# A change to a kernel

A Trainium2 kernel in Tile. Each change is traced through the code before it is run; then its result is given, and at the end why.

## The inputs

From the reference program:

~~~python
D_MODEL = 1024
BATCH = 1
SEQ = 512
DEPTH = 2
CHUNK = 64
N_META = 16
N_HEADS_A = 8
HEAD_DIM = 64
D_A = N_HEADS_A * HEAD_DIM
N_IDX_HEADS = 8
IDX_DIM = HEAD_DIM
TOPK_MAX = 256
POOL_WINDOWS = (2, 4, 8, 16)
N_POOL_GROUPS = len(POOL_WINDOWS)
D_B = D_MODEL // 2
POOL_GROUP_DIM = D_B // N_POOL_GROUPS
Q_BLOCK = 128
ROPE_THETA = 10000.0
EPS = 1e-6
NEG_INF = -1e30
IN_WIDTHS = (D_A, HEAD_DIM, HEAD_DIM, D_A, D_B, D_B, N_IDX_HEADS * IDX_DIM, IDX_DIM, N_IDX_HEADS, 2 * D_MODEL)
D_IN = sum(IN_WIDTHS)
kernel_name = 'hybrid_dsa_pool_gated_block'
_drawn_inputs = setup_inputs
def setup_inputs(seed: int = 0) -> dict:
    key = jax.random.key(seed)
    ks = jax.random.split(key, 12)
    def nrm(k, shape, scale):
        return scale * jax.random.normal(k, shape, jnp.float32)
    return {
        'x': nrm(ks[0], (BATCH, SEQ, D_MODEL), 1.0),
        'meta_tokens': nrm(ks[1], (N_META, D_MODEL), 1.0),
        'norm_gain': 1.0 + nrm(ks[2], (DEPTH, D_MODEL), 0.05),
        'w_in': nrm(ks[3], (DEPTH, D_MODEL, D_IN), D_MODEL ** -0.5),
        'q_norm_gain': 1.0 + nrm(ks[4], (DEPTH, HEAD_DIM), 0.05),
        'k_norm_gain': 1.0 + nrm(ks[5], (DEPTH, HEAD_DIM), 0.05),
        'pool_w': nrm(ks[6], (DEPTH, N_POOL_GROUPS, POOL_GROUP_DIM, POOL_GROUP_DIM), POOL_GROUP_DIM ** -0.5),
        'pool_b': nrm(ks[7], (DEPTH, D_B), 0.02),
        'pool_scale': 1.0 + nrm(ks[8], (DEPTH, D_B), 0.1),
        'w_branch_a': nrm(ks[9], (DEPTH, D_A, D_MODEL), D_A ** -0.5),
        'w_branch_b': nrm(ks[10], (DEPTH, D_B, D_MODEL), D_B ** -0.5),
        'w_out': nrm(ks[11], (DEPTH, D_MODEL, D_MODEL), D_MODEL ** -0.5),
    }
def setup_inputs(seed=0):
    import zlib
    import numpy as np
    out = dict(_drawn_inputs(seed))
    spreads = {}
    factors = {'q_norm_gain': 8.0, 'k_norm_gain': 8.0, 'pool_b': 6.016}
    for name, (base, spread) in spreads.items():
        noise = np.random.default_rng([zlib.crc32(name.encode()), seed]).standard_normal(out[name].shape)
        drawn = base * np.exp(spread * noise) if base else spread * noise
        out[name] = jnp.asarray(drawn.astype(out[name].dtype))
    for name, factor in factors.items():
        out[name] = (out[name] * factor).astype(out[name].dtype)
    return out
~~~

## The kernel

This version passes the check below. Parts that the changes do not touch are left out, as marked.

~~~python
from collections import deque
from contextlib import ExitStack, nullcontext
import concourse.bass as bass
import concourse.tile as tile
from concourse import mybir
from concourse._compat import with_exitstack
F32 = mybir.dt.float32
F32R = mybir.dt.float32r
AF = mybir.ActivationFunctionType
OP = mybir.AluOpType
AX = mybir.AxisListType
D = 1024
KT = D // 128
T = 528
NM = 16
# ... lines 16 to 22 left out
HB = 272
NCOL = 968
LB = 6
PB = 4
# ... lines 27 to 41 left out
LEAD = 5
# ... lines 43 to 47 left out
HOME = ({(0, 3): (0, 1), (1, 0): (2, 3), (1, 1): (4, 5), (1, 2): (6, 7)}, {(0, mi): (2 * mi, 2 * mi + 1) for mi in range(4)})
# ... lines 49 to 54 left out
class Metered:
    def __init__(self, engine, cost):
        self.engine, self.cost, self.us = engine, cost, 0.0
    def __getattr__(self, name):
        fn = getattr(self.engine, name)
        def call(*a, **k):
            self.us += self.cost(name, *a)
            return fn(*a, **k)
# ... lines 63 to 75 left out
def dve_cost(name, out, a=None, *rest):
# ... lines 77 to 80 left out
    return {"match_replace": 0.13, "tensor_tensor_reduce": 0.18}.get(name, 0.07) + n * each
@with_exitstack
def tile_block(ctx: ExitStack, tc: tile.TileContext, x, meta, w_in, pool_w, w_a, w_b, w_out, rows, hgain, c_tab, out):
    nc = tc.nc
    act, gp = nc.scalar, nc.gpsimd
    pe, dve = Metered(nc.tensor, pe_cost), Metered(nc.vector, dve_cost)
    one = ctx.enter_context(tc.tile_pool(name="one", bufs=1))
    wpool = ctx.enter_context(tc.tile_pool(name="wpool", bufs=2))
    tmp = ctx.enter_context(tc.tile_pool(name="tmp", bufs=2))
# ... lines 90 to 101 left out
    for l in range(2):
# ... lines 103 to 105 left out
        chunks.append([(wi[:, :, 2176:2432], 0)])
        plain.add(len(chunks))
        chunks.append([(wi[:, :, 512:640], 0), (wi[:, :, 2688:2816], 128)])
# ... lines 109 to 123 left out
    W = {"load": 0, "prep": 0, "use": 0}
# ... lines 125 to 130 left out
        raws[c] = [wpool.tile(shape, F32, tag="raw", name="raw", bufs=4) for s in range(2)]
# ... lines 132 to 146 left out
    prep_q = deque()
    hold = [10 ** 6]
    popped = [0]
    progress = {}
    def prep_one():
        popped[0] += 1
        prep_q.popleft()()
    def w_tile():
        return wpool.tile([128, 1024], F32R, tag="w", name="w", bufs=8)
    def w_prep_enqueue(casts_first=False, after=None):
# ... lines 157 to 165 left out
        if c in mixed:
            prep_q.extend(mixed_prep(c))
            return
        if c in joint:
            prep_q.extend(joint_prep(c))
# ... lines 171 to 195 left out
        def minus(s):
            t = split(1)
            act.activation(t, raws[c][s], AF.Copy, scale=-1.0)
            gp.dma_start(t, raws[c][s], accum_op=OP.add)
        def plus(s):
            t = split(0)
            act.copy(t, raws[c][s])
            if s == 1:
                del raws[c]
                w_load()
                with tc.issue_after(added[0]):
                    first_sum(c + 1)
        def highs():
            with tc.issue_after(after) if after else nullcontext():
                high(0)
                high(1)
        if casts_first:
            prep_q.extend((highs, lambda: low(0), lambda: low(1)))
        elif c in by_dma:
            prep_q.extend((lambda: minus(0), lambda: minus(1), lambda: plus(0)))
            if c in metas:
                prep_q.append(lambda: meta_queries(metas[c], raws[c]))
            prep_q.append(lambda: plus(1))
        else:
            prep_q.extend((lambda: high(0), second, lambda: low(1)))
    def joint_prep(c):
# ... lines 222 to 226 left out
        def place(p, which):
            if not two:
                two.append(one.tile([128, 2, 1024], F32R, tag="D", name="wj"))
                two.append(one.tile([128, KT * T], F32R, tag="C", name="KI"))
                KI[0] = two[1][:, :2 * T].rearrange("p (s t) -> p s t", s=2)
            if which == 0 and p < 2:
                t = two[0][:, p]
            elif which == 0 or p == 0:
                i = 2 * T + 1024 * (p - 2 if which == 0 else 2)
# ... lines 236 to 238 left out
            t = t[:, :2 * (256 + KV)].rearrange("p (k e) -> p k e", k=2)
            (his, los)[which].extend(t[:, k] for k in range(2))
            return t
        def high(p):
            t = place(p, 0)
            for e, r in parts(p, 0):
                with tc.issue_after(squared[0]) if squared[0] else nullcontext():
                    act.copy(t[:, :, e], r)
            return t
        def low(p):
            t = place(p, 1)
            for e, r in parts(p, 0):
                dve.tensor_sub(t[:, :, e], r, f(hi[p][:, :, e]))
            if p == 3:
                del raws[c]
                w_load()
        hi = {}
        def step(highs, lows):
            for p in highs:
                hi[p] = high(p)
# ... lines 259 to 265 stand in the diff
        if c in mixed:
            with tc.issue_after(summed[0]) if summed[0] else nullcontext():
                summed[0] = gp.dma_start(raws[c][0][:, 1], raws[c][0][:, 0], accum_op=OP.add).ins
    def mixed_prep(c):
        r0, r1 = raws[c]
        blk = {"a11": r0[:, 0], "a21": r0[:, 1], "a12": r1[:, 0], "a22": r1[:, 1]}
        src = {"a11": "a11", "a12": "a12", "a22": "a22", "s3": "a21", "s2": "s2", "s1": "a11", "s4": "a12"}
        ops = ready[c]
        soon = c <= len(chunks) - 2
        def hi(n):
            t = w_tile().rearrange("p (s k e) -> p s k e", s=2, k=4)
            ops[n] = t
            with marked():
                act.copy(t[:, 0], blk[src[n]])
        def lo(n):
            if n in SOFT.get(c - len(chunks) // 2, ()):
                with marked():
                    act.activation(ops[n][:, 1], blk[src[n]], AF.Copy, scale=-1.0)
                gp.dma_start(ops[n][:, 1], blk[src[n]], accum_op=OP.add)
            else:
# ... lines 286 to 290 left out
        def i1():
# ... lines 292 to 295 left out
            gp.dma_start(blk["a12"], blk["s2"], accum_op=OP.add)
# ... lines 297 to 319 left out
            w_load()
        def counted(fn):
            def item():
                fn()
                progress[c] += 1
            return item
        progress[c] = 0
        return [counted(fn) for fn in (i0, i1, i2, i3, i4, i5, i6, i7, i8)]
    def flush_prep():
        while prep_q:
            prep_one()
    def chunk(ahead=True):
        flush_prep()
        c = W["use"]
        W["use"] += 1
        if ahead:
            w_prep_enqueue()
        return ready.pop(c)
    pend = deque()
# ... lines 339 to 346 stand in the diff
                try:
                    next(fill[0])
                    break
                except StopIteration:
                    fill.popleft()
    credit = [0.0]
    sel = deque()
    spare, seen, share = [0.0], [0.0, 0.0], [FULL]
    trickle = deque()
    def half_done():
        for _ in range(2):
            if trickle:
                trickle.popleft()()
        credit[0] += rate[0] / 2
        n = int(credit[0])
        credit[0] -= n
        pump(n)
    def group_done():
        count[0] += 1
        due = [p for p in pend if p[0] <= count[0]]
        for p in due:
            pend.remove(p)
# ... lines 369 to 371 left out
        if prep_q and hold[0]:
# ... lines 373 to 377 left out
        while spare[0] > 0 and sel:
# ... lines 379 to 385 left out
    def flush():
        while pend:
            pend.popleft()[1]()
    def drain():
        while fill:
# ... lines 391 to 410 left out
        ps = bank("d")
# ... lines 412 to 415 left out
    first, kv = w_place(), w_place()
# ... lines 417 to 420 left out
    for s in range(2):
        w_fetch(first, s)
# ... lines 423 to 437 left out
    RES = [one.tile([128, KT, T], F32, tag="R", name="res")]
    dram = ctx.enter_context(tc.tile_pool(name="dram", bufs=1, space=bass.MemoryType.DRAM))
    KK = one.tile([128, 2, T], F32R, name="KK")
    KI = {}
# ... lines 442 to 454 left out
    def sheet(n, name):
        if n > HB:
            return tmp.tile([128, 544], F32, tag="L", name=name, bufs=LB)
        return tmp.tile([128, HB], F32, tag="tt", name=name, bufs=6)
    def tables(l, keys):
        if keys:
            gk = tmp.tile([128, 64], F32, tag="gk", name="gk", bufs=1)
            gp.tensor_scalar(gk, gains[:, 1, l], -0.125, None, op0=OP.mult)
        g = gk if keys else gains[:, 0, l]
        def bc(g):
            return g[:, None, :].to_broadcast([128, 5, 64])
        def sw(g):
            return g.rearrange("p (a d) -> p a d", a=2)[:, None, ::-1, :].to_broadcast([128, 5, 2, 32])
        s4 = stab.rearrange("p t (a d) -> p t a d", a=2)
        gp.tensor_tensor(Cg, ctab, bc(g), op=OP.mult)
        gp.tensor_tensor(Sg.rearrange("p t (a d) -> p t a d", a=2), s4, sw(g), op=OP.mult)
    def inv_rms(o, i, eng=gp, more=None):
# ... lines 472 to 476 left out
        return gp.tensor_tensor(o, o, half, op=OP.pow).ins
    hhi = one.tile([128, KT, T], F32R, name="hhi")
    hlo = one.tile([128, KT, T], F32R, name="hlo")
    H = hhi, hlo
    NF = [None]
    NM = []
    def norm_half(l, hf, rstd, lag=1, pool=(1, 3, 5, 7), warm_up=False):
        a, n = (0, HB) if hf == 0 else (HB, T - HB)
        rb = bank("a")
        for t in ((0, 1, 2) if hf == 0 else (3, 4)):
# ... lines 487 to 492 left out
        if hf == 0:
            NF[0] = [one.tile([128, 4, T], F32, tag=tag, name="nf") for tag in ("Ahi", "Alo")]
        nf = [NF[0][k // 4][:, k % 4, a:a + n] for k in range(KT)]
        for k in range(KT + lag):
# ... lines 497 to 501 left out
            if k >= lag:
                j = k - lag
                (gp if j in pool else dve).tensor_sub(hlo[:, j, a:a + n], nf[j], f(hhi[:, j, a:a + n]))
        return end.ins
# ... lines 506 to 511 left out
    def meta_sum(ps, n, then):
        part = tmp.tile([128, HB], F32, tag="tt", name="part", bufs=6)
        act.copy(part[:, :n], ps[:, :n])
        def add():
            total = bank("a")
            pe.matmul(total[:16, :n], fold[:, :16], part[:, :n], start=True, stop=True)
            then(total)
        later(add, 1)
    def meta_queries(g, raw):
        ps = bank("v")
        by_columns(ps, 256, [(lambda k: NM[k // 4][:, k % 4, :], lambda k: raw[k // 4][:, k % 4, :])])
        dst = qm[:, 4 * g:4 * g + 4, :]
        later(lambda: meta_sum(ps, 256, lambda total: q_post(0, total, True, dst, g)), 1)
    def tok_group(t, w, mid=None, e=256):
        s, m = TOK[t]
        ps = bank("d")
        for h in H:
# ... lines 529 to 532 left out
            if mid:
                mid(h is hlo)
# ... lines 535 to 541 left out
    def plain_trio(raw, mid):
# ... lines 543 to 546 left out
        mid()
# ... lines 548 to 550 left out
        ps = bank("v" if t == 4 else "d")
# ... lines 552 to 557 left out
        ps = bank("d")
# ... lines 559 to 570 left out
    def kv_post(l, t, ps, near=False):
# ... lines 572 to 578 left out
        t1 = tmp.tile([128, HB], F32, tag="tt", name="t1", bufs=6)
        t2 = tmp.tile([128, HB], F32, tag="tt", name="t2", bufs=6)
        v1 = t1[:m, :128].rearrange("p (g d) -> p g d", g=2)
        for g, (C, S) in enumerate(((Cg, Sg), (ctab, stab))):
            dve.tensor_tensor(v1[:, g], p2[:, g], C[:m, t], op=OP.mult)
            dve.tensor_tensor(t2[:m, 64 * g:64 * g + 64].rearrange("p (a d) -> p a d", a=2),
                              p2[:, g].rearrange("p (a d) -> p a d", a=2)[:, ::-1, :],
                              S[:m, t].rearrange("p (a d) -> p a d", a=2), op=OP.mult)
        if t:
            act.activation(V[:, t - 1, :], ps[:, 64:128], AF.Copy, scale=0.5)
            act.activation(wab[:, t - 1], ps[:, 192:200], AF.Abs, scale=IDX_SCALE)
            act.activation(wsg[:, t - 1], ps[:, 192:200], AF.Sign, scale=-1.0 if t == 1 else 1.0)
        else:
            act.activation(VM, ps[:m, 64:128], AF.Copy, scale=0.5)
            def meta_values():
                rp = bank("a")
                pe.matmul(rp[:, :64], repl, VM, start=True, stop=True)
                vs = tmp.tile([128, HB], F32R, tag="tt", name="vs", bufs=6)
                act.copy(vs[:, :64], rp[:, :64])
                dve.tensor_sub(vs[:, 64:128], rp[:, :64], f(vs[:, :64]))
                for hh in range(2):
                    dve.tensor_scalar(BV[:, hh], f(vs[:, :64]), hm4[:, hh:hh + 1], None, op0=OP.mult)
# ... lines 601 to 607 stand in the diff
        def second():
            dve.tensor_scalar(t1[:m, :64], t1[:m, :64], rk[:m], None, op0=OP.mult)
            act.copy(k4[:, :, 0], b1)
        def third():
            dve.tensor_sub(k4[:, :, 1], b1, f(k4[:, :, 0]))
        def trans():
            tp = bank("a", F32R)
            for j in range(4):
                pe.transpose(tp[:, j * 128:j * 128 + m], ks[:m, j, :], identr[:m, :m])
            t4 = f(tp).rearrange("p (g j c) -> p g j c", g=2, j=2)
            act.copy(KK[:, :, s:s + m], t4[:, 0, :, :m])
            act.copy(KI[0][:, :, s:s + m], t4[:, 1, :, :m])
        for fn, n in zip((second, third, trans), KVN[t] if near else (1, 2, 4)):
            later(fn, n)
    def q_post(t, ps, normed, dst, g=0, near=False):
        s, m = TOK[t]
        p3 = ps[:m, :256].rearrange("p (h d) -> p h d", h=4)
        t1 = tmp.tile([128, HB], F32, tag="tt", name="t1", bufs=6)
        t2 = tmp.tile([128, HB], F32, tag="tt", name="t2", bufs=6)
        v1 = t1[:m, :256].rearrange("p (h d) -> p h d", h=4)
        C, S = (Cg[:m, t], Sg[:m, t]) if normed else (ctab[:m, t], stab[:m, t])
        dve.tensor_tensor(v1, p3, C[:, None, :].to_broadcast([m, 4, 64]), op=OP.mult)
        dve.tensor_tensor(t2[:m, :256].rearrange("p (h a d) -> p h a d", h=4, a=2), swapped(ps[:m, :256], 4),
                          S.rearrange("p (a d) -> p a d", a=2)[:, None, :, :].to_broadcast([m, 4, 2, 32]), op=OP.mult)
        if normed:
            sq = tmp.tile([128, HB], F32, tag="tt", name="sq", bufs=6)
            act.activation(sq[:m, :256], ps[:m, :256], AF.Square, scale=HD ** -0.5)
            ss = small(4, "ss4")
            rq = small(4, "rq")
        def norms():
            dve.tensor_reduce(ss[:m], sq[:m, :256].rearrange("p (h d) -> p h d", h=4), axis=AX.X, op=OP.add)
            inv_rms(rq[:m] if t == 0 else RQ[:, t - 1, 4 * g:4 * g + 4], ss[:m], gp if l else dve)
        if normed and t == 0:
            norms()
        added[0] = gp.tensor_tensor(t1[:m, :256], t1[:m, :256], t2[:m, :256], op=OP.add).ins
        if normed or near:
            qs = tmp.tile([128, 544], F32R, tag="L", name="qs", bufs=LB)[:, :512].rearrange("p (h c) -> p h c", h=4)
        else:
            qs = tmp.tile([128, 4, 128], F32R, tag="P", name="qs", bufs=PB)
        def second():
            if normed and t == 0:
                dve.tensor_tensor(v1, v1, rq[:m, :, None].to_broadcast([m, 4, 64]), op=OP.mult)
            act.copy(qs[:m, :, 0:64], v1)
            if normed and t:
                norms()
        def third():
            dve.tensor_sub(qs[:m, :, 64:128], v1, f(qs[:m, :, 0:64]))
        def trans():
            tp = bank("a", F32R)
            for h in range(4):
                pe.transpose(tp[:, h * 128:h * 128 + m], qs[:m, h, :], identr[:m, :m])
            act.copy(dst, f(tp).rearrange("p (h c) -> p h c", h=4)[:, :, :m])
        later(second, 1)
        later(third, 1 if near else QN if normed else QI)
        later(trans, JT if near else QN + 1 + l if normed else QI + 1)
    SC = {}
    def index_steps(i, g, qS):
        n = NK[i]
        for hh in range(4):
# ... lines 667 to 675 left out
            later(lambda h=h, r=r: accumulate(i, h, r), 1)
            yield
    def accumulate(i, h, r):
# ... lines 679 to 684 left out
        if h == NH - 1:
# ... lines 686 to 689 left out
            if i % 2:
                sel.append(topk_steps([i - 1, i]))
    def topk_steps(tiles):
# ... lines 693 to 702 left out
        eng = dve if tiles[0] else gp
# ... lines 704 to 709 left out
    SIL = {}
    split_q = []
    def attention(ensure, later_rate, on):
        st, pvs, pms, turned = {}, {}, {}, []
        mid = iter(())
        def logits(u):
            i, j = divmod(u, 4)
            if j == 0:
                ensure(i)
                pms[i] = tmp.tile([128, NH, 16], F32, tag="pm", name="pm")
                if i == 0:
                    gp.tensor_scalar(NR, RQ, -1.0, None, op0=OP.mult)
            st[u] = []
            for hh in range(2):
                h = 2 * j + hh
                qS = QS[i, h // 4][:, h % 4, :]
                for pi, (o, w) in enumerate(KPARTS[i]):
# ... lines 727 to 729 left out
                    st[u].append((hh, pi, o, w, ps))
# ... lines 731 to 749 left out
        def scale(u):
# ... lines 751 to 755 left out
            for hh in range(2):
# ... lines 757 to 760 left out
                (gp if j < 3 else dve).tensor_scalar(pms[i][:, 2 * j + hh, :], L[hh][:, 0:16], rs[:, hh:hh + 1], None, op0=OP.mult)
            st[u] = L
        def turn(u):
# ... lines 764 to 766 left out
            for b0 in range(1, i + 2, 2):
# ... lines 768 to 775 left out
                pts.append((bs, pt))
# ... lines 777 to 786 left out
        def meta_split(i):
# ... lines 788 to 791 left out
            later(lambda: dve.tensor_sub(p4[:, :, 1], src, f(p4[:, :, 0])), 1)
# ... lines 793 to 802 left out
        def gated(i):
            s = TOK[i + 1][0]
            dst = SIL["a"][:, :, s:s + 128]
            dve.tensor_tensor(dst, pvs[i].rearrange("p (a c) -> p a c", a=4), dst, op=OP.mult)
            split_q.append((s, 128))
        for u in range(-1, 18):
            while u == 4 and not SIL["ready"]:
                yield
            mid = meta_attn(qm) if u == 6 and l == 0 else mid if u == 7 else iter(())
# ... lines 812 to 821 left out
            next(mid, None)
# ... lines 823 to 827 left out
            if 1 <= u <= 16:
                turned.append(u - 1)
                if u % 4 == 0 or (u > 8 and u % 2 == 0):
                    while turned:
# ... lines 832 to 836 left out
            next(mid, None)
# ... lines 838 to 842 left out
            next(mid, None)
            yield
    def meta_attn(qm):
        ps = bank("a")
# ... lines 847 to 868 left out
        dst = SIL["a"][:, :, 0:16]
        dve.tensor_tensor(dst, pv[:, :64].rearrange("p (a c) -> p a c", a=4), dst, op=OP.mult)
        split_q.append((0, 16))
        yield
    def sums_of_h(l, s0, n2):
        ts_ = one.tile([128, 2, 2, 4, T // 2], F32R, tag="R", name="hsum")
        c0, c1 = slice(s0, s0 + n2), slice(s0 + n2, s0 + 2 * n2)
        far = dram.tile([128, 2, 2, 2, n2], F32, name=f"far{l}")
        nf = NF[0]
        t1_ = []
        def sums(g):
# ... lines 880 to 885 left out
            act.copy(ts_[:, 1, 0, k, :n2], a1)
            act.copy(ts_[:, 0, 0, k, :n2], b1)
        def lows(g):
# ... lines 889 to 892 left out
            dve.tensor_sub(ts_[:, 1, 1, k, :n2], a1, f(ts_[:, 1, 0, k, :n2]))
            dve.tensor_sub(ts_[:, 0, 1, k, :n2], b1, f(ts_[:, 0, 0, k, :n2]))
        back = {}
        def fetch(w, g):
            if (w, g) == (0, 1):
                back[w, g] = [(slice(k, k + 1), sheet(n2, "hsheet")[:, None, :n2]) for k in (2, 3)]
            else:
                t = sheet(T, "hsheet")
                back[w, g] = [(slice(2 * g, 2 * g + 2), t[:, :2 * n2].rearrange("p (k c) -> p k c", k=2))]
            for k, t in back[w, g]:
                dma(t, far[:, w, g, k.start - 2 * g:k.stop - 2 * g])
        def high(w, g):
            if w == 0 and not t1_:
                t1_.append(one.tile([128, 2, 4, T // 2], F32R, tag="Alo", name="hsum1"))
            for k, t in back[w, g]:
                act.copy(H[0][:, k, c1] if w else t1_[0][:, 0, k, :n2], t)
        def low(w, g):
            for k, t in back.pop((w, g)):
                hi, lo = [H[s][:, k, c1] if w else t1_[0][:, s, k, :n2] for s in range(2)]
                dve.tensor_sub(lo, t, f(hi))
        early = deque([lambda: sums(0), lambda: lows(0), lambda: sums(1), lambda: lows(1)])
        late = deque([lambda: fetch(1, 0), lambda: fetch(1, 1), lambda: high(1, 0), lambda: low(1, 0),
                      lambda: high(1, 1), lambda: low(1, 1), lambda: fetch(0, 0), lambda: fetch(0, 1)])
        def last_sum():
            for g in range(2):
                high(0, g)
            for g in range(2):
                low(0, g)
        operands = {
            "a11": lambda s, k: H[s][:, k, c0],
            "a12": lambda s, k: H[s][:, 4 + k, c0],
            "s4": lambda s, k: H[s][:, 4 + k, c1],
            "s1": lambda s, k: t1_[0][:, s, k, :n2],
            "s2": lambda s, k: ts_[:, 0, s, k, :n2],
            "s3": lambda s, k: ts_[:, 1, s, k, :n2],
            "a22": lambda s, k: H[s][:, k, c1],
        }
        return early, late, last_sum, operands
    ROLES = [(0, 1, 2), (2, 0, 1), (1, 2, 0)]
    NEEDS = {"a11": 2, "a12": 2, "s2": 4, "s1": 5, "s3": 6, "s4": 7, "a22": 8}
    def group_of_products(r, base, n2, operands, total, direct, mid=None):
        c = W["use"]
        W["use"] += 1
        ops = ready[c]
        w_prep_enqueue()
        bs = [bank("d") for _ in range(3)]
        U, S, X = (bs[i] for i in ROLES[r % 3])
        done = [0]
        def product(ps, name, start):
            while progress[c] <= NEEDS[name]:
                prep_one()
            B, wt = operands[name], ops[name]
            for k in range(4):
                for e, (x, y) in enumerate(((0, 0), (0, 1), (1, 0))):
                    pe.matmul(ps[:, :n2], wt[:, x, k], B(y, k), start=start and k == e == 0,
                              stop=k == 3 and e == 2, skip_group_check=True)
        def end():
            done[0] += 1
            group_done()
            while prep_q and (popped[0] < base + 9 * r + LEAD + done[0] * 9 // 7 or (mid and done[0] > 4)):
                prep_one()
        def out(ps, name):
            o = sheet(n2, name)[:, :n2]
            mark[0] = act.copy(o, ps[:, :n2]).ins
            return o
        product(U, "a11", True)
        p1 = out(U, "p1")
        end()
        product(X, "a12", True)
        end()
        product(U, "s2", False)
        u = out(U, "u2")
        total(0, 0, X, p1)
        end()
        product(S, "s1", True)
# ... lines 968 to 980 stand in the diff
        ready.pop(c)
    def mix_gates(sa, zb, ta, s0, n2, operands, splits, alos):
        base = popped[0] - progress[W["use"]]
        for q in range(-2, 8):
            if q == -1:
                share[0] = FULL
            def gate(eh, t, src, in_sheet=False):
                j = 2 * q + eh
                sign = -1.0 if eh else 1.0
                cs = slice(s0 + t * n2, s0 + (t + 1) * n2)
                if q < 0:
                    th = sheet(n2, "th")[:, :n2]
                    act.activation(th, src, AF.Tanh, scale=0.5)
                    d = sa[:, j + 4, cs]
                    later(lambda: dve.scalar_tensor_tensor(d, th, sign, src, op0=OP.add, op1=OP.mult),
                          3 if in_sheet else 2)
                elif q < 4:
                    th = src if in_sheet else sheet(n2, "th")[:, :n2]
                    act.activation(th, src, AF.Tanh, scale=0.5 * sign)
                    d = zb[:, j, cs]
                    later(lambda: dve.scalar_tensor_tensor(d, th, 1.0, d, op0=OP.add, op1=OP.mult), 2)
                else:
                    act.activation(ta[j - KT][:, cs], src, AF.Tanh, scale=0.5 * sign)
            def total(eh, t, ps, part):
                cs = slice(s0 + t * n2, s0 + (t + 1) * n2)
                o = sa[:, 2 * q + eh + 4, cs] if q < 0 else sheet(n2, "c")[:, :n2]
                dve.tensor_tensor(o, ps[:, :n2], part, op=OP.add)
                gate(eh, t, o, True)
            if q >= 4:
                for j in (2 * q - KT, 2 * q + 1 - KT):
                    ta[j] = tmp.tile([128, T], F32, tag="B", name="ta", bufs=8)
            group_of_products(q + 2, base, n2, operands, total, gate, alos if q == 7 else None)
            splits()
            if q == -1:
                later(lambda: SIL.update(ready=True), 4)
    def sums_of_first(ta, n2):
        c0, c1 = slice(0, n2), slice(n2, 2 * n2)
        t1 = one.tile([128, 2, 4, n2], F32R, tag="D", name="osum1")
        own = {}
        def sums(ks, part):
            for k in ks:
                a0, a1, b0, b1 = ta[k][:, c0], ta[k][:, c1], ta[4 + k][:, c0], ta[4 + k][:, c1]
                if part == 0:
                    dve.tensor_tensor(a0, a0, a1, op=OP.subtract)
                    act.copy(t1[:, 0, k], a0)
                elif part == 1:
                    dve.tensor_tensor(a1, b1, a1, op=OP.subtract)
                elif part == 2:
                    dve.scalar_tensor_tensor(b1, b1, -1.0, a0, op0=OP.mult, op1=OP.subtract)
                else:
                    dve.scalar_tensor_tensor(b0, b1, -1.0, b0, op0=OP.mult, op1=OP.subtract)
        src = {2: lambda k: ta[4 + k][:, c1], 3: lambda k: ta[k][:, c1], 4: lambda k: ta[4 + k][:, c0]}
        def high(n, k):
            if n not in own:
                own[n] = one.tile([128, 2, 4, n2], F32R, tag={2: "Ahi", 3: "Alo", 4: "C"}[n], name=f"osum{n}")
            act.copy(own[n][:, 0, k], src[n](k))
            if n in OPOOL:
                act.activation(own[n][:, 1, k], f(own[n][:, 0, k]), AF.Copy, scale=-1.0)
                gp.dma_start(own[n][:, 1, k], src[n](k), accum_op=OP.add)
# ... lines 1040 to 1042 left out
        def low1(k):
            dve.tensor_sub(t1[:, 1, k], ta[k][:, c0], f(t1[:, 0, k]))
# ... lines 1045 to 1056 left out
        operands = {
# ... lines 1058 to 1060 left out
            "s1": lambda s, k: t1[:, s, k],
# ... lines 1062 to 1065 left out
        return sums, items, low1, operands
    def sums_of_merged(ta):
        c0, c1 = slice(16, 272), slice(272, 528)
        t1 = one.tile([128, 2, 4, 256], F32R, tag="D", name="osum1")
        t4 = []
        t2 = [tmp.tile([128, 4, 128], F32R, tag="P", name="osum2", bufs=PB).rearrange("p (s a) c -> p s (a c)", s=2)
# ... lines 1072 to 1074 left out
        def first(k):
            a0, a1 = ta[k][:, c0], ta[k][:, c1]
            dve.tensor_tensor(a0, a0, a1, op=OP.subtract)
            act.copy(t1[:, 0, k], a0)
            later(lambda: dve.tensor_sub(t1[:, 1, k], a0, f(t1[:, 0, k])), 1)
        def sums(k):
# ... lines 1081 to 1083 left out
            act.copy(t2[k][:, 0], b1)
            act.copy(t3[k][:, 0], a1)
        def lows(k):
            dve.tensor_sub(t2[k][:, 1], ta[4 + k][:, c1], f(t2[k][:, 0]))
# ... lines 1088 to 1091 left out
        def last_high(k):
            if not t4:
                t4.append(one.tile([128, 2, 4, 256], F32R, tag="C", name="osum4"))
# ... lines 1095 to 1097 left out
        operands = {
# ... lines 1099 to 1101 left out
            "s1": lambda s, k: t1[:, s, k],
            "s2": lambda s, k: t2[k][:, s],
# ... lines 1104 to 1106 left out
        return first, sums, lows, fourth, last_high, last_low, operands
    def turned_out(j, t):
# ... lines 1109 to 1112 left out
        ot = tmp.tile([128, HB], F32, tag="tt", name="ot", bufs=6)
# ... lines 1114 to 1116 left out
    def mix_out(operands):
        base = popped[0] - progress[W["use"]]
        for q in range(2):
            def add(eh, t, src):
# ... lines 1121 to 1123 left out
                later(lambda: turned_out(j, t), 2)
            def total(eh, t, ps, part):
# ... lines 1126 to 1128 left out
            group_of_products(q, base, 256, operands, total, add)
# ... lines 1130 to 1133 left out
    def x_half(hf, after=None):
        a, n = (0, HB) if hf == 0 else (HB, T - HB)
        ts_ = (0, 1, 2) if hf == 0 else (3, 4)
        raised, marks = None, []
        for t in ts_:
            s, m = TOK[t]
            src = mt if t == 0 else xt[:, t - 1, :]
            if t == 2:
# ... lines 1142 to 1144 left out
                squared = act.activation(junk[:m, :D // 2], src[:, D // 2:], AF.Square, scale=D ** -0.5,
                                         accum_out=ss1[:m]).ins
            else:
                with tc.issue_after(after) if after else nullcontext():
                    squared = act.activation(junk[:m], src, AF.Square, scale=D ** -0.5, accum_out=ss0[:m, t:t + 1]).ins
            marks.append(squared)
        for c in (slice(0, 2), slice(2, 3)) if hf == 0 else (slice(3, 5),):
            with tc.issue_after(raised) if raised else nullcontext():
                raised = inv_rms(rstd[:, c], ss0[:, c], more=ss1 if c.start == 2 else None)
        return marks
    def x_turned(tiles, squared):
        for t in tiles:
# ... lines 1157 to 1159 left out
            for k0 in range(0, KT, kk):
# ... lines 1161 to 1164 left out
                with tc.issue_after(squared):
# ... lines 1166 to 1172 left out
    for b in range(2):
        NM.append(tmp.tile([128, 4, 32], F32, tag="pm", name="nm"))
# ... lines 1175 to 1177 left out
    gp.tensor_tensor(hm4, hmask[:, 0:4], hmask[:, 4:8], op=OP.add)
    tables(0, True)
    hooks = {0: lambda: None}
    ends = []
    for l in range(2):
        full = [(0, 0, HB, 0), (1, HB, T - HB, 0)]
        halves = full if l == 0 else [(1, 16, T - 16, 0)]
        if l == 0:
            KI[0] = one.tile([128, 2, T], F32R, tag="C", name="KI")
        rate[0], share[0] = R_IDX, FULL
        def index_queries(t, g, w, mid=None, e=256):
            qi = tmp.tile([128, 4, 128], F32R, tag="B", name="qi", bufs=8)
            ps = tok_group(t, w, mid, e)
            later(lambda: q_post(t, ps, False, qi, near=e > 256), 1)
            if e > 256:
                later(lambda: kv_post(l, t, ps[:, 256:], True), 1)
            later(lambda: fill.append(index_steps(t - 1, g, qi)), JF if e > 256 else FI)
# ... lines 1195 to 1200 left out
        if l == 0:
            raised = x_half(1, halved)
            hooks[1] = lambda hf: x_turned((3 + hf,), raised[hf])
            for t in (1, 2):
                later(lambda t=t, ps=pss[t]: kv_post(l, t, ps), 1)
            later(lambda ps=pss[0]: meta_sum(ps, KV, lambda total: kv_post(l, 0, total)), 1)
            group_done()
        else:
            W["prep"] += 1
            for t in range(1, 5):
                mid = {4: lambda second: [prep_one() for _ in range(2)] if second else None,
                       2: lambda second: hooks[1](second)}.get(t)
                index_queries(t, 0, w, mid, 256 + KV)
# ... lines 1214 to 1218 left out
                if t == 1:
# ... lines 1220 to 1222 left out
                    later(lambda ps=ps: meta_sum(ps, KV, lambda total: kv_post(l, 0, total, True)), 1)
# ... lines 1224 to 1226 left out
        for what, t in (("q", 1), ("q", 2), ("k", 3), ("k", 4), ("q", 3), ("q", 4)) if l == 0 else ():
            if what == "k":
                ps = plain_group(t, raws[kv])
                later(lambda t=t, ps=ps: kv_post(l, t, ps), 1)
            else:
                index_queries(t, 0, w, hooks[1] if t == 1 else None)
                if (l, t) == (0, 1):
                    ends.append(norm_half(0, 1, rstd, LAG1))
            group_done()
            if (what, t) == ("q", 2):
                w_prep_enqueue(True, ends[0])
            if (what, t) == ("k", 4):
                del raws[kv]
                w_load()
        w = chunk()
        kept = dram.tile([128, KT, T], F32, name=f"kept{l}")
        for t in range(1, 5):
            index_queries(t, 1, w)
            for k in (2 * t - 2, 2 * t - 1):
                dma(kept[:, k, :], RES[0][:, k, :])
            group_done()
        s0, n2 = (0, T // 2) if l == 0 else (16, (T - 16) // 2)
        early, late, last_sum, operands = sums_of_h(l, s0, n2)
        def queries(g):
            w = chunk()
# ... lines 1252 to 1262 stand in the diff
            for mi in range(2):
                j = 2 * c + mi
                for hf, a, n, o in halves:
                    ps = dense(w, mi, a, n)
                    th = sheet(n, "th")
                    act.activation(th[:, :n], ps[:, :n], AF.Tanh, scale=0.5)
                    later(lambda th=th, ps=ps, j=j, a=a, n=n: dve.scalar_tensor_tensor(
                        sb[:, j, a:a + n], th[:, :n], 1.0, ps[:, :n], op0=OP.add, op1=OP.mult), 1)
                    group_done()
                    if hf and early:
                        early.popleft()()
        pw = tmp.tile([128, 4, 128], F32, tag="B", name="pw", bufs=8)
        nc.sync.dma_start(pw, pool_w[l].rearrange("g c d -> c g d"))
        mhi = one.tile([128, 4, T], F32R, tag="Ahi", name="mhi")
        mlo = one.tile([128, 4, T], F32R, tag="Alo", name="mlo")
        def finish(j, u, cur):
            dve.scalar_tensor_tensor(cur[:, 16:544], cur[:, 16:544], 1.0 / (2 << j), u[:, 16:544], op0=OP.mult,
                                     op1=OP.subtract)
        def mix(j, u, pj, l=l, pw=pw, sb=sb, mhi=mhi, mlo=mlo, halves=halves):
# ... lines 1282 to 1284 left out
            for hf, a, n, o in halves:
                ps = bank("a")
                pe.matmul(ps[:, :n], pw[:, j, :], pj[:, 16 + a:16 + a + n], start=True, stop=True)
                pss.append(ps)
            def second():
                for (hf, a, n, o), ps in zip(halves, pss):
# ... lines 1291 to 1293 left out
            def third():
                for hf, a, n, o in halves:
                    dve.scalar_tensor_tensor(mlo[:, j, a:a + n], sb[:, j, a:a + n], s, f(mhi[:, j, a:a + n]),
                                             op0=OP.mult, op1=OP.subtract)
            later(second, 1)
            later(third, 2)
        drain()
        for c in (1, 0):
            w = chunk()
            for mi in (1, 0):
                j = 2 * c + mi
                u = tmp.tile([128, 544], F32, tag="L", name="u", bufs=LB)
                gp.memset(u[:, 0:16], 0.0)
                for hf, a, n, o in full:
                    ps = dense(w, mi, a, n)
# ... lines 1309 to 1311 left out
                for e in range(j + 1):
# ... lines 1313 to 1315 left out
                    gp.tensor_tensor(nxt[:, lo_:544], cur[:, lo_:544], cur[:, lo_ - d:544 - d], op=OP.add)
                    other = cur if cur is not u else None
                    cur = nxt
                gp.tensor_tensor(cur[:, 16:32], cur[:, 16:32], rect[:, j, :], op=OP.mult)
                later(lambda j=j, u=u, cur=cur: finish(j, u, cur), UF + j // 2)
                later(lambda j=j, u=u, cur=cur: mix(j, u, cur), UF + 1 + l + j // 2)
        zb = one.tile([128, KT, T], F32, tag="C", name="zb")
# ... lines 1323 to 1325 left out
        sa = one.tile([128, 4, T], F32, tag="D", name="sila")
        SIL.update(a=sa, ready=False)
        def attend():
            def ensure(i):
                while len(sel) > (1 if i < 2 else 0):
# ... lines 1331 to 1337 left out
        late.appendleft(lambda: None)
        for c in range(2):
# ... lines 1340 to 1343 left out
            for mi in range(4):
                j = 4 * c + mi
                if l and j == KT - 1:
                    spare[0] -= 1.8
                for hf, a, n, o in halves:
                    ps = dense(w, mi, a, n, (mhi, mlo), 4)
                    act.copy(zb[:, j, a:a + n], ps[:, :n])
                    if late and (l == 1 or hf):
                        late.popleft()()
                    group_done() if hf else half_done()
        hold[0] = 10 ** 6
        last_sum()
        fill.append(attend())
        rate[0] = R_ATT[l][0]
        ahi = one.tile([128, 4, T], F32R, tag="Ahi", name="ahi")
        alo = one.tile([128, 4, T], F32R, tag="Alo", name="alo")
        alo_q = []
        def splits():
            while split_q:
                a, n = split_q.pop(0)
                act.copy(ahi[:, :, a:a + n], sa[:, :, a:a + n])
                alo_q.append((a, n))
        def alos(keep=0):
            while len(alo_q) > keep:
                a, n = alo_q.pop(0)
                dve.tensor_sub(alo[:, :, a:a + n], sa[:, :, a:a + n], f(ahi[:, :, a:a + n]))
        mix_gates(sa, zb, ta, s0, n2, operands, splits, alos)
        drain()
        splits()
        alos()
        flush()
        for c in range(2):
            w = chunk()
            if l == 0 and c:
# ... lines 1378 to 1386 stand in the diff
                    dve.tensor_add(d, d, zb[:, j, a:a + n])
                    act.copy(hhi[:, j, a:a + n], d)
                    if j < KT - 1:
                        pool_end = gp.tensor_sub(hlo[:, j, a:a + n], d, f(hhi[:, j, a:a + n]))
                        added[0] = pool_end.ins
                    else:
# ... lines 1393 to 1405 stand in the diff
        if l == 0:
            sq = tmp.tile([128, 544], F32, tag="L", name="sqs", bufs=LB)
            mm = one.tile([128, 5], F32, name="msq")
            dve.memset(mm, 1.0)
            def squares(j, cs, d):
                n = cs.stop - cs.start
                t = tmp.tile([128, HB], F32, tag="tt", name="tq", bufs=6)
                act.activation(t[:, :n], d, AF.Square, scale=D ** -0.5)
                gp.tensor_tensor(sq[:, cs], sq[:, cs], t[:, :n], op=OP.add)
            def out_group(w, mi, j, halves):
                for hf, a, n, o in halves:
                    ps = dense(w, mi, a, n, late="k" if j == hf == 0 else False)
                    d = RES[0][:, j, a:a + n]
                    dve.scalar_tensor_tensor(d, ps[:, :n], 0.5, d, op0=OP.mult, op1=OP.add)
                    if j == 0:
                        act.activation(sq[:, a:a + n], d, AF.Square, scale=D ** -0.5)
                    elif j < KT - 1:
                        t = tmp.tile([128, HB], F32, tag="tt", name="tq", bufs=6)
                        act.activation(t[:, :n], d, AF.Square, scale=D ** -0.5)
                        gp.tensor_tensor(sq[:, a:a + n], sq[:, a:a + n], t[:, :n], op=OP.add)
                    else:
                        t = last[hf] = tmp.tile([128, HB], F32, tag="tt", name="tl", bufs=6)
                        squared[0] = act.activation(t[:, :n], d, AF.Square, scale=D ** -0.5).ins
                    group_done()
            last = {}
            def stats(hf):
                sp = bank("a")
                for t in ((0, 1, 2) if hf == 0 else (3, 4)):
                    s, m = TOK[t]
                    o = s - hf * HB
                    pe.matmul(sp[:m, t:t + 1], sq[:, s:s + m], ones, start=True, stop=False)
                    pe.matmul(sp[:m, t:t + 1], last[hf][:, o:o + m], ones, start=False, stop=True)
                c = slice(0, 3) if hf == 0 else slice(3, 5)
                for m, cc in ((16, slice(0, 1)), (128, slice(1, 3))) if hf == 0 else ((128, c),):
# ... lines 1440 to 1443 left out
            for mi in range(2):
                out_group(w, mi, mi, halves)
            while trickle:
                trickle.popleft()()
            base = popped[0] - progress[W["use"]]
            for q in range(2):
                def add(eh, t, src):
                    j = 2 + 2 * q + eh
                    cs = slice(t * n2, (t + 1) * n2)
# ... lines 1453 to 1455 left out
                def total(eh, t, ps, part):
                    o = sheet(n2, "c")[:, :n2]
                    dve.tensor_tensor(o, ps[:, :n2], part, op=OP.add)
                    add(eh, t, o)
                group_of_products(q, base, n2, operands, total, add)
# ... lines 1461 to 1463 left out
            with tc.issue_after(mark[0]):
                tables(1, True)
            for hs in (halves[:1], halves[1:]):
                for mi in range(2):
                    out_group(w, mi, 6 + mi, hs)
# ... lines 1469 to 1471 left out
            hooks = {0: lambda: stats(1), 1: lambda hf: None if hf else norm_half(1, 1, mm, LAG3)}
        else:
            def rows(c, t, w, half=lambda: None):
# ... lines 1475 to 1478 left out
                rt = tmp.tile([128, HB], F32, tag="tt", name="rt", bufs=6)
                mark[0] = act.copy(rt[:, :256], tp[:, :256]).ins
# ... lines 1481 to 1490 left out
                ot = tmp.tile([128, HB], F32, tag="tt", name="ot", bufs=6)
# ... lines 1492 to 1494 left out
            for t in range(1, 5):
                first(t - 1)
                later(lambda k=t - 1: sums(k), 1)
                later(lambda k=t - 1: lows(k), 2)
# ... lines 1499 to 1502 left out
            later(lambda: [fourth(k) for k in range(4)], 1)
            later(lambda: [last_high(k) for k in (0, 1)], 1)
            later(lambda: [last_high(k) for k in (2, 3)], 2)
            later(lambda: [last_low(k) for k in (0, 1)], 3)
            later(lambda: [last_low(k) for k in (2, 3)], 4)
            mix_out(operands)
            rows(1, 4, w, flush)
_INS = ['x', 'meta_tokens', 'w_in', 'pool_w', 'w_branch_a', 'w_branch_b', 'w_out']
_OUT = (1, 512, 1024)
# ... lines 1512 to 1516 left out
def _tables():
    import numpy as np
    inv = np.array(_INV_FREQ, np.uint32).view(np.float32)
    ang = (np.arange(T, dtype=np.float32)[:, None] * inv[None, :]).astype(np.float64)
# ... lines 1521 to 1534 left out
def kernel(**inputs):
# ... lines 1536 to 1543 left out
    given += [("rows", np.concatenate(rows)), ("head_gains", np.concatenate(heads)), ("tables", _tables())]
    for name, a in given:
        arrays[f"in_{name}_dram"] = a
        args.append(nc.dram_tensor(f"in_{name}_dram", a.shape, mybir.dt.from_np(a.dtype), kind="ExternalInput").ap())
    args.append(nc.dram_tensor("out_0_dram", _OUT, F32, kind="ExternalOutput").ap())
# ... lines 1549 to 1552 left out
~~~

## The check

Each version is built for the chip and then run in the instruction-level simulator with its race detector on. The run must end, and the outputs must be finite and agree with the reference within bounds. A version can fail by a data race, a semaphore race, a deadlock, NaN or inf, wrong values, a read of memory that it has not written, or a refusal by the build. The simulator fills memory that was never written with NaN and refuses most reads of bytes that still belong to an earlier tile. Tile gives a tile its slot at its first write; tiles of one tag take their slots in the order in which the code first writes them, while other ready work may be reordered; a deadlock over slots is found when the kernel is built. The race detector takes semaphore waits and drains, with what follows from them, as order. Queue order serves between TensorE's matmuls and transposes, except in the row-tile case below; on another engine it does not order a compute instruction's write after an earlier compute instruction's read, whatever the distance. It also counts as data races, when nothing orders them, two engines on one PSUM bank and 32-partition quadrant, reads included; two matmuls from different row tiles of one tiling mode into one bank and quadrant; and two Pool instructions in which different Q7 cores both read or both write the same 16 partitions, the cores being counted from each operand's start partition. A wait on an engine's compute instruction covers its earlier compute instructions. Most reads of SBUF or PSUM bytes last written under another tensor's name are refused, padding included.

## Change 1, to the kernel above

~~~diff
--- before.py
+++ after.py
@@ -259,7 +259,7 @@
             for p in lows:
                 low(p)
         return [lambda a=a: step(*a) for a in JOINT]
-    added, mark, summed, squared = [None], [None], [None], [None]
+    added, mark, summed, squared, turned_in = [None], [None], [None], [None], [None]
     def marked():
         return tc.issue_after(mark[0]) if mark[0] else nullcontext()
     def first_sum(c):
@@ -339,8 +339,8 @@
     fill = deque()
     count = [0]
     rate = [1]
-    def later(fn, n=2):
-        pend.append((count[0] + n, fn))
+    def later(fn, n=2, first=False):
+        (pend.appendleft if first else pend.append)((count[0] + n, fn))
     def pump(n=1):
         for _ in range(n):
             while fill:
@@ -601,7 +601,7 @@
                     dve.scalar_tensor_tensor(BV[:, hh], f(vs[:, 64:128]), hm4[:, 2 + hh:3 + hh], f(BV[:, hh]),
                                              op0=OP.mult, op1=OP.add)
             later(meta_values, 3)
-        gp.tensor_tensor(t1[:m, :128], t1[:m, :128], t2[:m, :128], op=OP.add)
+        turned_in[0] = gp.tensor_tensor(t1[:m, :128], t1[:m, :128], t2[:m, :128], op=OP.add).ins
         ks = tmp.tile([128, 4, 128], F32R, tag="P", name="ks", bufs=PB)
         k4 = ks[:m].rearrange("p (g a) (b d) -> p g a b d", g=2, b=2)
         b1 = v1[:, :, None, :].to_broadcast([m, 2, 2, 64])
@@ -968,13 +968,17 @@
         p5 = out(S, "p5")
         end()
         if mid:
-            mid()
+            mid(2)
         product(U, "s3", False)
         total(1, 1, U, p5)
         end()
+        if mid:
+            mid(0)
         product(S, "s4", False)
         total(0, 1, S, u)
         end()
+        if mid:
+            mid(0)
         product(U, "a22", False)
         direct(1, 0, U[:, :n2])
         end()
@@ -1252,11 +1256,12 @@
             for t in range(1, 5):
                 dst = QS[t - 1, g] = tmp.tile([128, 4, 128], F32R, tag="B", name="qq", bufs=8)
                 ps = tok_group(t, w)
-                later(lambda t=t, ps=ps, dst=dst: q_post(t, ps, True, dst, g), 1)
+                later(lambda t=t, ps=ps, dst=dst: q_post(t, ps, True, dst, g), 1, l == 1)
                 group_done()
         if l:
             credit[0], spare[0] = 0.6, CAP
-        tables(l, False)
+        with tc.issue_after(turned_in[0]):
+            tables(l, False)
         sb = one.tile([128, 4, T], F32, tag="D", name="silb")
         for c in range(2):
             w = chunk()
@@ -1378,9 +1383,12 @@
                 osums, oitems, low1, operands = sums_of_first(ta, n2)
             if l and c:
                 first, sums, lows, fourth, last_high, last_low, operands = sums_of_merged(ta)
-            for mi in range(4):
+            pieces = [(mi, h) for mi in range(4) for h in (halves if l == 0 else [(0, 16, HB - 16, 0), (1, HB, T - HB, 0)])]
+            if l and c == 0:
+                pieces[1:3] = pieces[2:0:-1]
+            for mi, (hf, a, n, o) in pieces:
                 j = 4 * c + mi
-                for hf, a, n, o in (halves if l == 0 else [(0, 16, HB - 16, 0), (1, HB, T - HB, 0)]):
+                if True:
                     ps = dense(w, mi, a, n, (ahi, alo), 4, True)
                     d = ta[j][:, a:a + n]
                     dve.scalar_tensor_tensor(d, d, 1.0, ps[:, :n], op0=OP.add, op1=OP.mult)
@@ -1393,13 +1401,13 @@
                         dve.tensor_sub(hlo[:, j, a:a + n], d, f(hhi[:, j, a:a + n]))
                     if hf:
                         group_done()
-                if l == 0 and c:
+                if l == 0 and c and hf:
                     for ks, part in OWHEN.get(mi, ()):
                         osums(ks, part)
                         if part == 0:
                             for k in ks:
                                 later(lambda k=k: low1(k), 1)
-                for k in HOME[l].get((c, mi), ()):
+                for k in HOME[l].get((c, mi), ()) if hf else ():
                     if k == 0:
                         RES[0] = one.tile([128, KT, T], F32, tag="R", name="res")
                     dma(RES[0][:, k, :], kept[:, k, :])
~~~

### Trace

1. The hunks in diff order:
   - Line 262 adds the list cell `turned_in`.
   - `later` gains `first`, which uses `pend.appendleft`.
   - `kv_post` stores its Pool add's `.ins` in `turned_in[0]`.
   - `group_of_products` calls `mid(2)` after `s1`, `mid(0)` after `s3` and `mid(0)` after `s4`. This touches tile `alo`, tag "Alo".
   - `queries` passes `l == 1` as `first`. This touches tag "tt" (6 slots) and PSUM tag "d".
   - `tables(l, False)` is wrapped in `issue_after(turned_in[0])`. This touches `Cg` and `Sg` on Pool.
   - The branch-A loop runs over a flat list `pieces`, with entries 1 and 2 exchanged for l = 1, c = 0. This touches `ta`, `hhi`, `hlo` and `zb`.
   - The `osums` and `HOME` parts are gated by `hf`. This touches `RES[0]`, tag "R".

2. `turned_in`. Could it still be None at the first `tables(0, False)`? For l = 0, `kv_post` for t = 1 and 2 is queued with `later(..., 1)` just before a `group_done()`, and k3 and k4 follow with more groups after them. The four index groups and their `group_done()` calls then run before `tables(l, False)`. The cell holds an instruction by then. `gp.tensor_tensor(...).ins` is the form that `added[0]` already uses, and `gp` is the plain `nc.gpsimd`. The closure assigns an item rather than a name, so there is no scoping fault.

3. Can the new edge close a cycle? It runs from the two Pool multiplies of `tables` to a Pool add traced earlier. That add needs the two VectorE products in `t1` and `t2`, also traced earlier. Those products read the old `Cg`, so the overwrite already had to follow them. `tables(l, False)` skips `gk` and takes no new slot. The edge points backward only. NoSync carries no data order, and Tile still tracks the write after read on `Cg` and `Sg`.

4. `later(..., 1, l == 1)`. In `group_done`, `due` is built as a list before any removal, so an append at the left during tracing cannot disturb the walk. In `flush`, `popleft` runs until the deque is empty, and `q_post` appends its own followers at the right. Nothing is lost or run twice. The bound `t`, `ps` and `dst` are defaults, and `g` is the parameter of `queries`.

5. Data order when `q_post(t)` is traced ahead of the other due items. It reads `ps` (written by `tok_group` before the queueing), `Cg` and `Sg`, and writes fresh `t1`, `t2` and `sq`. Example with t = 3: the due set holds `q_post(3)`, `second` of t = 2 and perhaps `third` or `trans` of t = 1. Those touch their own `t1`, `qs` and `RQ[:, t - 1, ...]`, which are disjoint tiles or columns. No member of this set supplies bytes that `q_post(3)` reads. The `qs` tiles (tag "L") and `dst` tiles (tag "B") still get first writes in t order, from `second` and `trans`.

6. Slots of "tt". Each normed `q_post` takes three of six, so `t1` of t = 3 can need the slot of t = 1's `t1`, whose last reader `third` may now be traced after it. Is this a deadlock? `third` writes only into `qs`, whose slot `second` has already taken, and reads `t1`. It needs no "tt" slot and no data from `q_post(3)`. But `manual_schedule` keeps VectorE in the written order, so `third` cannot pass a write that lacks a slot; this is no deadlock only if `t1` and `t2` of t = 3 find slots that the Pool adds and the reduce in `norms` have freed. A pending gate update that reads a `th` sheet is in the same position: it needs only `th` and `ps`. `sq` of t = 1 is freed by the reduce in `norms`, which writes a small tile. `QN`, `small` and the index steps' tiles are left out, so their exact counts cannot be formed. No printed follower that releases a slot takes data from the newer `t1`.

7. PSUM. Tag "d" banks are read sooner, which only shortens their lives. `trans` takes "a" banks in the same t order. ScalarE (`Square`) and VectorE read the same bank of `ps`, and the Trainium skill's PSUM page names that pairing as a collision if they overlap. Tile serializes a same-bank pair of two engines within a tensor, and both accesses go through the one `ps`.

8. `mid`. The only non-None value is `alos`, passed at `q == 7`. Its printed signature is `alos(keep=0)`, so `mid(2)` and `mid(0)` are legal. Other callers pass None or omit it. With four entries queued, `mid(2)` handles two and `mid(0)` the other two. With two or fewer, `mid(2)` does nothing and `mid(0)` handles all. The second `mid(0)` finds nothing, since only `splits()` fills `alo_q` and it runs after the group.

9. "Alo" slot. `alo` shares one slot with `hsum1`, read as operand `s1`. Does any `alo` write get traced before the last `s1` product? `mid(2)` still stands after `product(S, "s1", True)` of the last group, and the later calls move writes further back. The remaining products `s3`, `s4` and `a22` read `ts_` and `H`. After `mix_gates`, `drain()`, `splits()` and `alos()` complete the columns before any `dense` reads them. Each `tensor_sub` reads `ahi` columns that `splits` copied before appending to `alo_q`.

10. `pieces`. For l = 0 the list is (0,h0), (0,h1), (1,h0) ... (3,h1), the old nest exactly. For l = 1, c = 0, `pieces[2:0:-1]` is entries 2 then 1, giving (0,h0), (1,h0), (0,h1), (1,h1), then the old order through (3,h1). All eight appear once, so every column 16 to 527 of j = 0..3 is written. c = 1 is unswapped. The unpack `mi, (hf, a, n, o)` matches the four-element tuples.

11. Does the exchange break a reader? Each piece uses its own `ps`, `d = ta[j][:, a:a + n]`, `zb` and `hhi`/`hlo` columns. `ta[0]` and `ta[1]` were both filled in `mix_gates`. Both halves of `ahi` and `alo` are complete by step 9. The inside of `dense` is left out, but it gets the same arguments per piece.

12. Gating by `hf`. Previously the `osums` and `HOME` parts ran once per mi, after the second half. With `hf` = 1 they run at that same point, so `osums` reads both halves of `ta[k]` finished. For l = 1, `HOME` gives (0,1) at mi = 0 after piece 2 and (2,3) after piece 3. `RES[0]` is therefore still created at k = 0 before any other load. `... if hf else ()` parses as the whole iterable. Its "R" slot held `hsum`, whose products ended in `mix_gates`. `kept` was filled long before in DRAM, under Tile's tracking. All eight k are loaded once.

13. Weighing. No step found a missing writer, an uncovered column, a backward dependency or an illegal operand. The riskiest change is `q_post` traced ahead of the items that free its "tt" slots. It closes if the six slots hold what is live at that point, which hidden constants leave in some doubt. The `alo` write closes on `product(S, "s1", True)` preceding `mid(2)`. The forecast is that the version passes.

Verdict before the run: it passes the check (chance of passing: 87 in 100).

### Result

The version passed the check. It also gave the right result on a Trainium2 chip.

## Why change 1 passed

A near version deadlocked:

~~~text
DeadlockException: Deadlock detected!
Tile res_4812 (needed by I-4813, InstDMACopy from kernel.py::1409) is waiting for a slot of tag 'R' of pool 'one' (bufs=1); all of that tag's slots are held by hsum_889.
Tile alo_2577 (needed by I-4469, InstTensorTensor from kernel.py::62) is waiting for a slot of tag 'Alo' of pool 'one' (bufs=1); all of that tag's slots are held by hsum1_2569.
Tile raw_4602 (needed by I-4604, InstDMACopy from kernel.py::141) is waiting for a slot of tag 'raw' (without tag= or offset=, a tile's tag is its name) of pool 'wpool' (bufs=4); all of that tag's slots are held by raw_4217, raw_4218, raw_4461, raw_4462.
[cut]
~~~

From that version to this one:

~~~diff
--- before.py
+++ after.py
@@ -931,5 +931,5 @@
     ROLES = [(0, 1, 2), (2, 0, 1), (1, 2, 0)]
     NEEDS = {"a11": 2, "a12": 2, "s2": 4, "s1": 5, "s3": 6, "s4": 7, "a22": 8}
-    def group_of_products(r, base, n2, operands, total, direct, mid=None, last=False):
+    def group_of_products(r, base, n2, operands, total, direct, mid=None):
         c = W["use"]
         W["use"] += 1
@@ -950,5 +950,5 @@
             done[0] += 1
             group_done()
-            while prep_q and (popped[0] < base + 9 * r + LEAD + done[0] * 9 // 7 or (last and done[0] > 4)):
+            while prep_q and (popped[0] < base + 9 * r + LEAD + done[0] * 9 // 7 or (mid and done[0] > 4)):
                 prep_one()
         def out(ps, name):
@@ -969,11 +969,15 @@
         end()
         if mid:
-            mid()
+            mid(2)
         product(U, "s3", False)
         total(1, 1, U, p5)
         end()
+        if mid:
+            mid(0)
         product(S, "s4", False)
         total(0, 1, S, u)
         end()
+        if mid:
+            mid(0)
         product(U, "a22", False)
         direct(1, 0, U[:, :n2])
@@ -1010,5 +1014,5 @@
                 for j in (2 * q - KT, 2 * q + 1 - KT):
                     ta[j] = tmp.tile([128, T], F32, tag="B", name="ta", bufs=8)
-            group_of_products(q + 2, base, n2, operands, total, gate, alos if q >= 6 else None, q == 7)
+            group_of_products(q + 2, base, n2, operands, total, gate, alos if q == 7 else None)
             splits()
             if q == -1:
~~~

The change could most easily have broken at the `alo` writes. `alo` and `hsum1` share tag "Alo" of pool `one`, which has one slot. `hsum1` (`t1_[0]`) is operand `s1` of every group, so its last reader is `product(S, "s1", True)` in the group with q = 7. VectorE issues in the written order here (`manual_schedule`), so an `alo` write traced while that product still has to come holds up the VectorE work behind it, and the build deadlocks if the product needs any of that work.

Two lines keep this right. `alos if q == 7 else None` gives `mid` only to the last group, and `mid(2)`, like both `mid(0)` calls, follows the `s1` product. What remains reads `ts_` (`s3`) and `H` (`s4`, `a22`).

The near version passed `alos if q >= 6 else None`. Its `mid()` in group q = 6 could therefore trace an `alo` subtraction before group q = 7 had read `hsum1`. The message names that pair: `alo_2577`, needed by I-4469, an InstTensorTensor, waits for the slot held by `hsum1_2569`.

The waits of `res_4812` on `hsum_889` and of `raw_4602` on the four raw tiles are likely consequences of the stopped last group; the message is cut, so the whole chain is not shown. The extra preparation condition matches in both versions: `last` was `q == 7`, and `mid` is now set only then.

The trace in hindsight. The forecast was right, and step 9 decided it: it names the shared slot, the last reader and the remaining products. Step 13 still ranked the "tt" reordering as riskier, which the near run does not bear on.

Step 6 is false where it says a gate update "needs only `th` and `ps`". The update in the loop that follows `tables(l, False)` also writes `sb[:, j, a:a + n]`, a tile of tag "D". For l = 1 its sheet has n = 512, above `HB` = 272, so that `th` is of tag "L", not "tt".

Step 3 miscounts: `kv_post` issues four VectorE products into `t1` and `t2`, and only the pair for g = 0 reads `Cg` and `Sg`; the other pair reads `ctab` and `stab`. Its conclusion stands, since the add needs all four.

Step 6 rested on left-out constants (`QN`, `small`, the index steps), and step 11 on the unseen inside of `dense`. The pass settles the slot doubt for this build, and the stated chip run gave the right result. Other values of `QN` were not run.

To carry over. When a change moves the first write of a tile in a one-slot tag across repeated groups, find the last group that reads the slot's earlier tile and check that the write is traced after that read.
